# A change to a kernel

A Trainium2 kernel in raw Bass. Each change is traced through the code before it is run; then its result is given, and at the end why.

## The inputs

From the reference program:

~~~python
D_MODEL = 1024
BATCH = 1
SEQ = 512
DEPTH = 2
DEC_BATCH = 1
DEC_SEQ = 256
PAST_LEN = 128
GRID_W = 64
EPS = 1e-6
GLA_HEADS = 4
GLA_KEY_DIM = D_MODEL // 2
GLA_VALUE_DIM = D_MODEL
GLA_DK = GLA_KEY_DIM // GLA_HEADS
GLA_DV = GLA_VALUE_DIM // GLA_HEADS
GATE_RANK = 16
GATE_NORMALIZER = 16.0
GLA_CHUNK = 64
ATT_HEAD_DIM = 64
ATT_Q_HEADS = D_MODEL // ATT_HEAD_DIM
ATT_KV_HEADS = 4
ATT_GROUP = ATT_Q_HEADS // ATT_KV_HEADS
ATT_Q_DIM = ATT_Q_HEADS * ATT_HEAD_DIM
ATT_KV_DIM = ATT_KV_HEADS * ATT_HEAD_DIM
ROPE_AXIS_DIM = ATT_HEAD_DIM // 2
ROPE_THETA = 10000.0
Q_BLOCK = 128
IN_SIZES = (GLA_KEY_DIM, GLA_KEY_DIM, GLA_VALUE_DIM, GATE_RANK, GATE_RANK, GLA_VALUE_DIM,
            ATT_Q_DIM, ATT_KV_DIM, ATT_KV_DIM, ATT_Q_DIM, D_MODEL, D_MODEL)
IN_DIM = sum(IN_SIZES)
kernel_name = 'hybrid_gla_axial_gqa_encoder'
_drawn_inputs = setup_inputs
def setup_inputs(seed: int = 0) -> dict:
    key = jax.random.key(seed)
    ks = jax.random.split(key, 16)
    f32 = jnp.float32
    nrm = lambda k, shape, s: jax.random.normal(k, shape, f32) * s
    return {
        'x_prompt': nrm(ks[0], (BATCH, SEQ, D_MODEL), 1.0),
        'x_sample': nrm(ks[1], (DEC_BATCH, DEC_SEQ, D_MODEL), 1.0),
        'norm_g': 1.0 + nrm(ks[2], (DEPTH, D_MODEL), 0.02),
        'w_in': nrm(ks[3], (DEPTH, D_MODEL, IN_DIM), D_MODEL ** -0.5),
        'w_gate_f': nrm(ks[4], (DEPTH, GATE_RANK, GLA_KEY_DIM), GATE_RANK ** -0.5),
        'b_gate_f': nrm(ks[5], (DEPTH, GLA_KEY_DIM), 0.1),
        'w_gate_b': nrm(ks[6], (DEPTH, GATE_RANK, GLA_KEY_DIM), GATE_RANK ** -0.5),
        'b_gate_b': nrm(ks[7], (DEPTH, GLA_KEY_DIM), 0.1),
        'gla_norm_g': 1.0 + nrm(ks[8], (DEPTH, GLA_DV), 0.02),
        'q_norm_g': 1.0 + nrm(ks[9], (DEPTH, ATT_HEAD_DIM), 0.02),
        'k_norm_g': 1.0 + nrm(ks[10], (DEPTH, ATT_HEAD_DIM), 0.02),
        'w_branch_a': nrm(ks[11], (DEPTH, GLA_VALUE_DIM, D_MODEL), GLA_VALUE_DIM ** -0.5),
        'w_branch_b': nrm(ks[12], (DEPTH, ATT_Q_DIM, D_MODEL), ATT_Q_DIM ** -0.5),
        'w_out': nrm(ks[13], (DEPTH, D_MODEL, D_MODEL), D_MODEL ** -0.5),
        'final_norm_g': 1.0 + nrm(ks[14], (D_MODEL,), 0.02),
    }
def setup_inputs(seed=0):
    import zlib
    import numpy as np
    out = dict(_drawn_inputs(seed))
    spreads = {}
    factors = {'norm_g': 2.878,
     'b_gate_f': 3.768,
     'b_gate_b': 4.066,
     'gla_norm_g': 6.425,
     'q_norm_g': 8.0,
     'k_norm_g': 8.0,
     'final_norm_g': 2.877}
    for name, (base, spread) in spreads.items():
        noise = np.random.default_rng([zlib.crc32(name.encode()), seed]).standard_normal(out[name].shape)
        drawn = base * np.exp(spread * noise) if base else spread * noise
        out[name] = __import__('jax').numpy.asarray(drawn.astype(out[name].dtype))
    for name, factor in factors.items():
        out[name] = (out[name] * factor).astype(out[name].dtype)
    return out
~~~

## The kernel

This version passes the check below. Parts that the changes do not touch are left out, as marked.

~~~python
from contextlib import contextmanager
import numpy as np
import concourse.bass as bass
from concourse import mybir
F32 = mybir.dt.float32
F32R = mybir.dt.float32r
U8 = mybir.dt.uint8
ALU = mybir.AluOpType
ACT = mybir.ActivationFunctionType
AX = mybir.AxisListType
P = 128
D = 1024
# ... lines 13 to 31 left out
GROUP = AH // KVH
GRID_W, ROPE_THETA = 64, 10000.0
UNITS = NTP + 1
# ... lines 35 to 44 left out
BG_BANK = 5
# ... lines 46 to 49 left out
def spread(first, steps, *parts):
    done, at_step = [], 0
    for last, tiles in parts:
        n = last - at_step
        done += [first + -(-(tiles - first) * (i + 1) // n) for i in range(n)]
        at_step, first = last, tiles
    assert len(done) == steps
    return done
def start_steps(block, first, done, blocks):
    return {i: -1 if i * NT < first else next((n for n, d in enumerate(done) if i * NT < d), len(done))
            for i in range(block, block + blocks)}
GLA_FIRST = KT * NT
GLA_STEPS = len(LEVELS) + 1
GLA_GROUPS = 2 * GH + 1
GLA_TURN = GLA_FIRST + BG_TILES
GLA_DONE = spread(GLA_FIRST, GLA_STEPS, (1, GLA_FIRST + 4), (5, GLA_FIRST + KT * NT), (9, GLA_TURN - 6), (GLA_STEPS, GLA_TURN))
# ... lines 66 to 69 left out
ATT_DONE = [[first + sum(tiles[:n + 1]) for n in range(GROUP * UNITS)] for first, tiles in zip(ATT_FIRST, ATT_TILES)]
ATT_DONE = [[u + (u % NT in (1, 5)) for u in done] for done in ATT_DONE]
ATT_PIECE = [done.index(KT * NT) for done in ATT_DONE]
for done, n in zip(ATT_DONE, ATT_PIECE):
    assert done[-1] == BG_TILES - ATT_TAIL and done[n - 1] == KT * NT - 2
Q_SLOT = 0, 1, 2, 0
Q_PARTS = [{3: (0, 1), 6: (2, 3), last: (4, 5)} for last in (11, 8, 8, 8)]
PAIR_END = (1, 3, 4)
ATT_START = [start_steps(0, first, done, BG_BLOCKS) for first, done in zip(ATT_FIRST, ATT_DONE)]
GLA_START = start_steps(GLA_FIRST // NT, GLA_FIRST, GLA_DONE, BG_BLOCKS)
# ... lines 80 to 89 left out
PER_TURN = {
    "sync gla projections": {
        "w_lo_done": 8, "w_used": 8},
    "sync gla background": {
        "w_lo_done": 16, "w_used": 16},
    "sync rope background": {
        "w_lo_done": 8, "w_used": 8},
    "sync attention background": {
# ... lines 98 to 103 left out
    "tensor rope background": {
# ... lines 105 to 124 left out
class Counts:
# ... lines 126 to 131 left out
    def skip(self, name, by):
        self.base.setdefault(name, self.start.get(name, 0))
        self.n[name] = self.n.get(name, 0) + by
# ... lines 135 to 138 left out
    def repeat(self, times, loop):
        per = PER_TURN.get(f"{self.who} {loop}", {})
        with self.eng.Fori(0, times) as i:
# ... lines 142 to 149 left out
            for name in self.n:
                by = self.n[name] - (0 if name in per else n.get(name, 0))
# ... lines 152 to 155 left out
        for name in self.n:
            self.base[name] = base.get(name, self.start.get(name, 0))
            self.n[name] = n.get(name, 0) + times * found.get(name, 0)
# ... lines 159 to 237 left out
        self.q_turned = sem("q_turned")
# ... lines 239 to 250 left out
def trunk(nc, x_prompt, x_sample, norm_g, w_in, w_gate_f, b_gate_f, w_gate_b, b_gate_b, gla_norm_g,
# ... lines 252 to 361 left out
    with nc.Block() as block:
        @block.sync
        def _(sp):
# ... lines 365 to 419 left out
            for layer in range(DEPTH):
# ... lines 421 to 426 left out
                with at.repeat(GH - 1, "gla background") as h:
# ... lines 428 to 438 left out
                with at.repeat(4, "rope background") as i:
                    load_group(w_in, layer, i * BGW + C_ZA, BGW)
                with at.repeat(KVH, "attention background") as g:
# ... lines 442 to 458 left out
        def _(pe):
# ... lines 460 to 478 left out
            def background(start, stop, bank0=BG_BANK, spare=0, turned=0):
                for u in range(start, stop):
                    i, t = divmod(u, NT)
                    k = i % KT
                    if t == 0:
                        pe.wait_ge(s.w_lo_done, at("w_lo_done"))
                    end = t == NT - 1
                    if i == 0:
                        t = (t + turned) % NT
                    if turned and u == NT - turned:
                        pe.wait_ge(s.drained, at.peek("drained", 0))
                    if k == 0 and t % 2 == 0:
                        pe.wait_ge(s.bg_free, at.peek("bg_free", 1 - 3 * spare))
                        at.skip("bg_free", 1)
                    out = ps[:, bank0 * HALF + t * BGW:bank0 * HALF + (t + 1) * BGW]
                    tok = slice(t * P, (t + 1) * P)
                    mm(out, act_hi[:, k, tok], w_hi[:, k % RING, 0:BGW], start=(k == 0 and t % 2 == 0), stop=False, skip_group_check=True)
                    mm(out, act_hi[:, k, tok], w_lo[:, k % RING, 0:BGW], start=False, stop=False, skip_group_check=True)
                    last = mm(out, act_lo[:, k, tok], w_hi[:, k % RING, 0:BGW], start=False, stop=(k == KT - 1), skip_group_check=True)
                    if end:
                        last.then_inc(s.w_used, 1)
# ... lines 500 to 586 left out
                        tok = slice((first + n) * P, (first + n + 1) * P)
                        last = three_passes(bank(b), o_hi[:, k, tok], o_lo[:, k, tok], w_hi[:, i % RING, :],
                                            w_lo[:, i % RING, :], k == 0, k == KT - 1)
                        if k == KT - 1:
                            last.then_inc(s.gemm_ready, 1)
                    (last if k < KT - 1 else pe.drain()).then_inc(s.w_used, 1)
                    turns(i)
                at.skip("drained", 2 * NH)
            def turn_normed(t, half, base, spare=0):
                if half == 0:
                    pe.wait_ge(s.hn_ready, at("hn_ready"))
                turn_step(hn[:, t % NH, half * HALF:(half + 1) * HALF], half, base, spare)
            def gemm_features():
                for k in range(KT):
                    pe.wait_ge(s.w_lo_done, at("w_lo_done"))
                    for b in range(8):
                        if k == 0:
                            pe.wait_ge(s.drained, at.peek("drained", QK1_FREE[b]))
                        col = slice(b // 2 * P, (b // 2 + 1) * P)
                        tok = slice(b % 2 * FH, (b % 2 + 1) * FH)
                        last = three_passes(bank(b, FH), w_hi[:, k % RING, col], w_lo[:, k % RING, col],
                                            act_hi[:, k, tok], act_lo[:, k, tok], k == 0, k == KT - 1)
                        if k == KT - 1:
                            last.then_inc(s.gemm_ready, 1)
                    (last if k < KT - 1 else pe.drain()).then_inc(s.w_used, 1)
                at.skip("drained", 8)
            def turn_step(src, m, base=6, spare=0):
                pe.wait_ge(s.turn_free, at.peek("turn_free", 1 - spare))
                at.skip("turn_free", 1)
                for j in range(4):
                    last = nc.tensor.transpose(ps[:, (base + m % 2) * HALF + j * P:(base + m % 2) * HALF + (j + 1) * P],
                                               src[:, j * P:(j + 1) * P], ident[:])
                last.then_inc(s.turned, 1)
            def half_of(src, half):
                return lambda t: turn_step(src[:, t, half * HALF:(half + 1) * HALF], t)
            def first_gates(d):
                if d == 0:
                    pe.wait_ge(s.gla_fix, at("gla_fix"))
                    pe.wait_ge(s.drained, at.peek("drained", 0))
                else:
                    pe.wait_ge(s.gate_used, at("gate_used"))
                for start, n in ((0, HALF), (HALF, TOK - HALF)):
                    z = Z_BANK * HALF + start
                    last = mm(ps[:, z:z + n], wg_fix[:, d, :], gl_t[:, start:start + n], start=True, stop=True)
                last.then_inc(s.gate_ready, 1)
            def gla_gates():
                pe.wait_ge(s.gla_fix, at("gla_fix"))
                pe.wait_ge(s.o_read, at("o_read"))
                for d, start, n in ((0, 0, HALF), (0, HALF, TOK - HALF), (1, 0, TOK - HALF), (1, TOK - HALF, HALF)):
                    z = 2 * HALF + d * TOK + start
                    last = mm(ps[:, z:z + n], wg_fix[:, d, :], gl_t[:, start:start + n], start=True, stop=True)
                last.then_inc(s.gate_ready, 1)
            def gla_levels(h, done, more):
                for n in range(GLA_STEPS):
                    pe.wait_ge(s.prod_free, at("prod_free"))
                    if n != 1:
                        pe.wait_ge(s.k_ready, at("k_ready"))
                    if n > 0:
                        pe.wait_ge(s.q_ready, at("q_ready"))
                    span = LEVELS[max(n - 1, 0)]
                    if span == 256:
                        for j in range(NTP):
                            i0, of = (2 * P, 0) if j < 2 else (0, 1)
                            last = mm(ps[:, j * 2 * P:(j + 1) * 2 * P], scaled[:, 4, j * P:(j + 1) * P],
                                      scaled[:, of, i0:i0 + 2 * P], start=True, stop=True)
                    elif span == 128:
                        for j in range(NT):
                            i = j ^ 1
                            last = mm(ps[:, j * P:(j + 1) * P], scaled[:, 4, j * P:(j + 1) * P],
                                      scaled[:, j % 2, i * P:(i + 1) * P], start=True, stop=True)
                    else:
                        chunk = QUARTER if span < QUARTER else CHUNK
                        for c in range(0, TOK, chunk):
                            to = c
                            if n == 0:
                                rhs = view(qk_t, h * (2 * TOK) + c, (1, chunk))
                            elif span == CHUNK:
                                to = c ^ CHUNK
                                rhs = scaled[:, c // CHUNK % 2, to:to + chunk]
                            else:
# ... lines 667 to 675 stand in the diff
                    out = ps[:, 2 * HALF + i * GV:2 * HALF + (i + 1) * GV]
                    terms = [(amat[:, i, :], i), (aoff1[:, i ^ 1, :], i ^ 1)]
                    if i < NTP:
                        terms += [(aoff2[:, j, i % 2, :], j) for j in ((2, 3) if i < 2 else (0, 1))]
                    for n, (a, j) in enumerate(terms):
                        last = mm(out, a, view(va, h * GV + j * D, (1, GV)), start=(n == 0), stop=(n == len(terms) - 1))
                last.then_inc(s.gla_o, 1)
            def turn_keys():
                pe.wait_ge(s.k_staged, at("k_staged"))
                for t in range(NT):
                    last = nc.tensor.transpose(ps[:, t * P:(t + 1) * P], view(k_st, t * P, (1, P)), ident[:])
                last.then_inc(s.k_turned, 1)
            def turn_queries(g, pair, tiles, b):
                for t in tiles:
                    col = g * (GROUP * DH) + pair * P
                    last = nc.tensor.transpose(ps[:, b * HALF + (t - tiles[0]) * P:b * HALF + (t - tiles[0] + 1) * P],
                                               q[:, t, col:col + P], ident[:])
                last.then_inc(s.q_turned, 1)
            def attention_group(g):
                def scores(n):
                    h, u = divmod(n, UNITS)
                    out = bank(n % 2)
                    if u < NTP:
                        parts = [(out, u, slice(0, SEQS[0]))]
                    else:
                        parts = [(out[:, i * 256:(i + 1) * 256], NTP + i, slice(SEQS[0], TOK)) for i in range(2)]
                    for o, t, keys in parts:
                        lhs = q_hl[:, Q_SLOT[h], t * P:(t + 1) * P]
                        mm(o, lhs, k_hh[:, keys], start=True, stop=False)
                        last = mm(o, lhs, k_ll[:, keys], start=False, stop=True)
                    last.then_inc(s.score, 1)
                def turn_p(n):
# ... lines 708 to 713 stand in the diff
                        last = nc.tensor.transpose(bank(pt_bank(n))[:, place * P:(place + 1) * P],
                                                   pr[:, n % 2, j * P:(j + 1) * P], ident[:])
                    last.then_inc(s.pr_turned, 1)
                def values(n):
                    h, u = divmod(n, UNITS)
                    if pairs_before(n) == 0:
                        pe.wait_ge(s.v_ready, at("v_ready"))
                    pe.wait_ge(s.pt_lo_ready, at.peek("pt_lo_ready", 0))
                    pe.wait_ge(s.o_summed, at("o_summed"))
                    nk, key, hi, lo = (4, 0, pt_hi, pt_lo) if u < NTP else (2, NTP, ps_hi, ps_lo)
                    for j in range(nk):
                        both = view(v_hl, (key + j) * 3 * DH + h % 2 * DH, (1, 2 * DH))
                        mm(ps[:, 3 * HALF:3 * HALF + 2 * P], both, hi[:, j, :], start=(j == 0), stop=False)
                        last = mm(ps[:, 3 * HALF:3 * HALF + 2 * P], both, lo[:, j, :], start=False, stop=(j == nk - 1))
                    last.then_inc(s.pv_done, 1)
                done, total = ATT_DONE[g], GROUP * UNITS
                pe.wait_ge(s.q_stack, at("q_stack", 2))
                pe.wait_ge(s.k_stack, at("k_stack", 2))
                for n in range(2):
                    scores(n)
# ... lines 734 to 740 stand in the diff
                        turn_queries(g, 1, Q_PARTS[g][n], pt_bank(n + 1))
                    if n == total - 1 and g + 1 < KVH:
                        turn_keys()
                        pe.wait_ge(s.pt_lo_ready, at.peek("pt_lo_ready", 0))
                        turn_queries(g + 1, 0, range(4), pt_bank(n + 1))
                    if n >= total - 2 and g + 1 == KVH:
                        turn_step(va[:, n - total + 2, 0:HALF], n - total + 2, 0)
                    if n > 0 and (n - 1) % UNITS in PAIR_END:
                        values(n - 1)
                    gate_background(done[n - 1] if n else ATT_FIRST[g], done[n])
                    at.skip("pt_lo_ready", 1)
                if g + 1 < KVH:
                    gate_background(done[-1], done[-1] + 4)
                    values(total - 1)
                    turn_queries(g + 1, 0, range(4, NT), pt_bank(total + 1))
                    gate_background(done[-1] + 4, BG_TILES)
                    return
                for t in range(2, NT):
                    gate_background(done[-1] + 2 * t - 4, done[-1] + 2 * t - 2)
                    if t == 3:
                        values(total - 1)
                    turn_step(va[:, t, 0:HALF], t, 0)
                gate_background(done[-1] + 2 * NT - 4, BG_TILES)
            def after_attention(t):
                if t == 0:
                    pe.wait_ge(s.turn_free, at.peek("turn_free", 2))
                if t == 3:
                    pe.wait_ge(s.o_summed, at.peek("o_summed", 1))
            def va_second(t):
                if t == 0:
                    pe.wait_ge(s.bg_free, at.peek("bg_free", 3))
                half_of(va, 1)(t)
            pe.sem_inc(s.w_used, RING)
            pe.wait_ge(s.ident_in, at("ident_in", 16))
            for t in range(NH):
                for half in range(2):
                    turn_normed(t, half, FIRST_BANKS[t], 2 if t > 0 else 0)
            for layer in range(DEPTH):
                gemm_gates(0, GL_BANKS[0])
                def second_half(k):
                    if H1_TURN <= k < H1_TURN + NH:
                        for half in range(2):
                            turn_normed(NH + k - H1_TURN, half, 2)
                gemm_features_half(0, QK0_BANKS[0], 7, second_half)
                gemm_gates(1, GL_BANKS[1])
                gemm_features_half(1, QK0_BANKS[1], 7, lambda k: None)
                gemm_features()
                for d in range(2):
                    def gates_at(k, d=d):
                        if k == Z_AT[d]:
                            first_gates(d)
                    gemm_tokens(lambda k, t: act_hi[:, k, t * P:(t + 1) * P], lambda k, t: act_lo[:, k, t * P:(t + 1) * P], after=gates_at)
                phase_end(pe, at, s.pe_phase, free=True)
                pe.wait_ge(s.gate_used, at("gate_used"))
                at.skip("o_read", 1)
                background(0, GLA_FIRST, turned=2)
                for h in range(GH - 1):
                    gla_levels(h, GLA_DONE, True)
                    pe.wait_ge(s.gate_used, at("gate_used", 2))
                    gla_values(h)
                gla_levels(GH - 1, GLA_DONE, False)
                gla_values(GH - 1)
                phase_end(pe, at, s.pe_phase, free=True)
                background(0, KT * NT)
                pe.wait_ge(s.o_read, at.peek("o_read", 2))
                pe.sem_inc(s.passed, 1)
                with at.repeat(ROPE_GROUPS // 2, "rope background"):
                    background(0, KT * NT, BG_BANK - 3, spare=1)
                    background(0, KT * NT, spare=1)
                phase_end(pe, at, s.pe_phase, free=True)
                pe.wait_ge(s.rot2_free, at("rot2_free", 3 * NT))
                pe.wait_ge(s.bg_free, at.peek("bg_free", 0))
                turn_queries(0, 0, range(4), pt_bank(0))
                turn_queries(0, 0, range(4, NT), pt_bank(1))
                gate_background(0, 8)
                turn_keys()
                gate_background(8, 18)
                for g in range(KVH):
                    attention_group(g)
                o_parts = (lambda k, at0, n: o_hi[:, k, at0:at0 + n]), (lambda k, at0, n: o_lo[:, k, at0:at0 + n])
# ... lines 821 to 834 left out
        def _(act):
# ... lines 836 to 989 left out
            def attention_group(g):
# ... lines 991 to 1034 left out
                total = GROUP * UNITS
                exp_scores(0)
                splits_at(-1)
                for n in range(total):
                    if n + 1 < total:
                        exp_scores(n + 1)
                    copy_pt(n)
                    if n in Q_PARTS[g]:
                        high_queries(1, Q_PARTS[g][n], pt_bank(n + 1))
                    if n > 0 and (n - 1) % UNITS in PAIR_END:
                        copy_low(n - 1)
                    if n == total - 1 and g + 1 < KVH:
                        high_keys()
                        high_queries(0, range(4), pt_bank(n + 1))
                    if n >= total - 2 and g + 1 == KVH:
                        turn_hi(o_hi, n - total + 2, n - total + 2, 0, 0)
                    for b in {ATT_PIECE[g]: (0, 1), ATT_PIECE[g] + 1: (2,)}.get(n, ()):
                        piece(0, b)
                    splits_at(n)
                ahead = [i for i in range(BG_BLOCKS) if ATT_START[g][i] == total] if g + 1 == KVH else []
# ... lines 1055 to 1057 left out
                copy_low(total - 1)
                if g + 1 < KVH:
                    high_queries(0, range(4, NT), pt_bank(total + 1))
                    splits_at(total)
# ... lines 1062 to 1087 left out
            for layer in range(DEPTH):
# ... lines 1089 to 1124 left out
                for i in range(GLA_FIRST // NT):
# ... lines 1126 to 1245 left out
        def _(pool):
# ... lines 1247 to 1321 left out
            for layer in range(DEPTH):
# ... lines 1323 to 1332 left out
                for i in range(GLA_FIRST // NT):
# ... lines 1334 to 1362 left out
        def _(dve):
# ... lines 1364 to 1594 left out
            def attention_group(g):
# ... lines 1596 to 1615 left out
                total = GROUP * UNITS
                for n in range(2):
                    row_max(n)
                for n in range(total):
                    if n + 2 < total:
                        row_max(n + 2)
                    lower_part(n)
                    if n in Q_PARTS[g]:
                        low_queries(1, Q_PARTS[g][n], pt_bank(n + 1))
                    if n > 0 and (n - 1) % UNITS in PAIR_END:
                        sum_parts(n - 1)
                    if n == total - 1 and g + 1 < KVH:
                        low_keys()
                        low_queries(0, range(4), pt_bank(n + 1))
                    if n >= total - 2 and g + 1 == KVH:
                        turn_lo(o_hi, o_lo, [(n - total + 2, n - total + 2)], 0, 0)
                if g + 1 == KVH:
                    turn_lo(o_hi, o_lo, [(2, 2)], 0, 0)
                sum_parts(total - 1)
# ... lines 1635 to 1637 left out
                if g + 1 < KVH:
                    low_queries(0, range(4, NT), pt_bank(total + 1))
# ... lines 1640 to 1770 left out
~~~

## The check

Each version is built for the chip and then run in the instruction-level simulator with its race detector on. The run must end, and the outputs must be finite and agree with the reference within bounds. A version can fail by a data race, a semaphore race, a deadlock, NaN or inf, wrong values, a read of memory that it has not written, or a refusal by the build. The simulator fills memory that was never written with NaN and refuses most reads of bytes that still belong to an earlier tile.

## Change 1, to the kernel above

~~~diff
--- before.py
+++ after.py
@@ -667,9 +667,9 @@
                                 rhs = view(scaled, TOK + c, (2 * span, chunk // (2 * span)), (span - TOK, 2), (1, span))
                             last = mm(ps[c % P:c % P + chunk, to:to + chunk], scaled[:, 4, c:c + chunk], rhs, start=True, stop=True)
                     last.then_inc(s.prod, 1)
-                    background(done[n - 1] if n else GLA_FIRST, done[n])
                     if more and n == GATE_STEP:
                         gla_gates()
+                    background(done[n - 1] if n else GLA_FIRST, done[n])
             def gla_values(h):
                 pe.wait_ge(s.a_ready, at("a_ready"))
                 for i in range(NT):
@@ -708,6 +708,7 @@
                     pe.wait_ge(s.exp_done, at("exp_done"))
                     pe.wait_ge(s.pt_lo_ready, at.peek("pt_lo_ready", -1))
                     if n - 1 in Q_PARTS[g]:
+                        scores(n + 2)
                         pe.wait_ge(s.q_stack, at("q_stack"))
                     for j in range(4):
                         place = j if n % UNITS < NTP else j % 2 * 2 + j // 2
@@ -734,7 +735,7 @@
                 gate_background(18 if g == 0 else 0, ATT_FIRST[g])
                 for n in range(total):
                     turn_p(n)
-                    if n + 2 < total:
+                    if n + 2 < total and n - 1 not in Q_PARTS[g]:
                         scores(n + 2)
                     if n in Q_PARTS[g]:
                         pe.wait_ge(s.pt_lo_ready, at.peek("pt_lo_ready", 0))
~~~

### Trace

1. The diff, hunk by hunk.
 - Hunk 1, `gla_levels`: `gla_gates()` now comes before `background(...)` at `n == GATE_STEP`. It touches PSUM columns from `2 * HALF`, `gla_fix`, `o_read`, `gate_ready`, and, in the background, `w_lo_done`, `bg_free` and `w_used`.
 - Hunk 2, `turn_p`: `scores(n + 2)` is inserted before the `q_stack` wait when `n - 1 in Q_PARTS[g]`. It touches `q_hl`, `k_hh`, `k_ll`, bank `n % 2` and `score`.
 - Hunk 3, loop: the old `scores(n + 2)` is skipped on those trips.

2. Hunk 1, memory. TOK is 512 + 256 = 768 and HALF is 512 fp32 columns. The gates write columns 1024 to 1024 + 1536 = 2560, which is banks 2, 3 and 4. The background writes from `BG_BANK` 5, six tiles of BGW columns, and the level products lie in columns 0 to 1023, banks 0 and 1. The two moved blocks share no bank. `wait_ge(s.o_read, ...)` travels with the gates, so the previous head's `gla_values` output in banks 2 to 4 stays guarded.

3. Hunk 1, counts and cycles. The background takes `w_lo_done` and `bg_free` (plus a `drained` peek when turned), while the gates take `gla_fix` and `o_read`. No name is shared, so the counter values do not shift. Could `o_read` or `gla_fix` wait on `w_used` from the background that now follows? The printed readers do not include the gate and GLA parts of the scalar and vector queues. Those lines are left out, so a cycle is neither shown nor excluded.

4. Hunks 2 and 3, which trips. NTP = 512/128 = 4, UNITS = 5, and GROUP = 4, so total = 20. `Q_PARTS[0]` is {3: (0, 1), 6: (2, 3), 11: (4, 5)}; the other groups have the last key 8. The moved trips are n = 4, 7, 12 for g = 0, and 4, 7, 9 otherwise. All have n + 2 < 20, so each score is issued exactly once, and the increments of `score` keep their order.

5. Is the score bank free at the new place? `scores(n + 2)` writes bank `n % 2`, used by unit n. The `exp_done` wait stands above the insertion, and the `pt_lo_ready` wait with peek -1 does too. The call therefore keeps both of these guards. The only wait lost ahead of it is `q_stack`.

6. Does any moved call need that wait? Values by hand:
 - n = 4: `scores(6)`, divmod gives h = 1, u = 1, slot 1. The pair being stacked is heads 2 and 3, in slots 2 and 0. No need.
 - n = 7: `scores(9)`, h = 1, u = 4, slot 1. No need.
 - n = 9, g ≥ 1: `scores(11)`, h = 2, u = 1, slot 2, tile 1. Tile 1 came with key 3, whose `q_stack` was waited for at n = 4. No need of the newest part.
 - n = 12, g = 0: `scores(14)`, h = 2, u = 4, so `parts` uses tiles `NTP + i` = 4 and 5 of slot 2. Those are exactly the tiles of key 11.

7. Is the stacking of tiles 4 and 5 ordered otherwise? At n = 11 the tensor queue runs `turn_queries(0, 1, (4, 5), pt_bank(12))`, which raises `q_turned`. The scalar queue runs `exp_scores(12)`, `copy_pt(11)`, then `high_queries(1, (4, 5), ...)`. So `exp_done` for unit 12 is signalled before the high queries and does not cover them. The vector queue runs `lower_part(11)`, then `low_queries`, so `pt_lo_ready` for unit 11 does not cover them either. Between the transposes and `scores(14)` stands only background work, whose waits concern weights and background banks.

8. The first wait that covers the tiles is `wait_ge(s.q_stack, at("q_stack"))` in `turn_p(12)`, now after `scores(14)`. The matmuls' reads of `q_hl[:, 2, 512:768]` are unordered with the writes that fill them. The Trainium skill's overview says engines run in parallel and meet only through semaphores, so elapsed background time gives no ordering.

9. Does the simulator meet another fault earlier? Groups start with g = 0, and n = 4 and n = 7 are clean. If the reads also ran before the writes in time, they would give stale data, but the missing order is certain on every schedule. Hunk 1's possible cycle comes earlier in the program but nothing printed supports it. The forecast is a data race on `q_hl` slot 2, tiles 4 and 5, at `scores(14)` of group 0.

Verdict before the run: it fails with a data race (chance of passing: 4 in 100).

### Result

The version failed with a data race.

~~~text
RaceCondition: Single-core race (core 0)
WRITE(q_hl_88) without proper synchronization with prior op READ(q_hl_88) which is PE instruction #3845, but this WRITE is only synchronized with PE instructions through #3831.
Prior Instruction I-5493 :  PE Matmult out=[dt.float32@ps_set:[[4096, 128], [1, 256]]] in=[dt.float32r@k_ll_86_set+512:[[768, 128], [1, 256]], dt.float32r@q_hl_88_set+2048:[[2304, 128], [1, 128]]] start_tensor_calc=False stop_tensor_calc=True tile_size=(128, 128) tile_position=(0, 0) 
Current Instruction I-16494 : ACT Activation wait:S[q_turned]>=5 out=[dt.float32r@q_hl_88_set+2048:[[2304, 64], [1, 256]]] in=[dt.float32@ps_set+1024:[[4096, 64], [1, 256]], 0, 1, 0] func=ActivationFunctionType.Copy 
~~~

## Trying a fix

Steps 6 to 8 found it: PE Matmult I-5493 reads `q_hl` offset 2048 = 2 * 768 + 512, slot 2, tile 4, in `scores(14)`; ACT I-16494, with `q_turned` >= 5, writes those 256 columns. A repair needs `q_stack` waited before this call; the other hoists may stay.

~~~diff
--- before.py
+++ after.py
@@ -708,6 +708,7 @@
                     pe.wait_ge(s.exp_done, at("exp_done"))
                     pe.wait_ge(s.pt_lo_ready, at.peek("pt_lo_ready", -1))
+                    if n - 1 in Q_PARTS[g] and n < 12:
+                        scores(n + 2)
                     if n - 1 in Q_PARTS[g]:
-                        scores(n + 2)
                         pe.wait_ge(s.q_stack, at("q_stack"))
                     for j in range(4):
@@ -736,5 +737,5 @@
                 for n in range(total):
                     turn_p(n)
-                    if n + 2 < total and n - 1 not in Q_PARTS[g]:
+                    if n + 2 < total and (n - 1 not in Q_PARTS[g] or n >= 12):
                         scores(n + 2)
                     if n in Q_PARTS[g]:
~~~

At n = 12 in group 0, `scores(14)` returns behind `turn_p(12)` and its `q_stack` wait. Calls at 4, 7 and, in later groups, 9 stay hoisted; they read slot 1, or slot 2 tile 1, covered at n = 4. The two conditions are complementary below n = 18, so every `score` increment occurs once and in order. The remaining risk is a left-out reader in later groups or the moved gates in the second layer; both seem small. Chance of passing: 91 in 100.

The patched version passed the check.

The run confirms that moving `scores(14)` of group 0 back behind the `q_stack` wait removes the race; the patched version was not run on a chip. The patch cures the fault. It gives up only the early call at n = 12 of group 0, while the calls at 4, 7 and 9 stay early. The `gla_gates()` move passed together with them, so neither is proven alone.

## Why change 1 failed

The rule is in the Trainium skill's overview: engines run in parallel, and only semaphores order them. Before the change, `turn_p(n)` came ahead of `scores(n + 2)`, so the tensor queue had passed the `q_stack` wait before it read the newest part. A chip could therefore multiply stale or half-filled queries.

The trace in hindsight. Steps 6 to 8 decided it.

Step 7 is false in "stands only background work": `turn_p(12)` also waits there on `exp_done` and `pt_lo_ready`. The step also names the wrong unit for `pt_lo_ready`. Each trip skips one count, and `values(total - 1)` after the loop peeks 0, so 0 at trip n means units through n - 1. The peek of -1 at n = 12 therefore reaches only unit 10, not unit 11. That is earlier still, and neither wait covers the stacking, so the finding stands.

Step 3 left a possible cycle from the moved `gla_gates()` open, on left-out lines. The patched version keeps that move and ran to its end, so the check met no such cycle. Step 6's case n = 9 for later groups also stays early in the patched version, and it passed. Neither was run separately.

To carry over. When an instruction is hoisted above a semaphore wait, work out for every trip which bytes it reads and writes, and check that the ordering that remains ahead of it still covers exactly those bytes. The last part of a split staging is where one trip can differ.
